# A change to a kernel

A Trainium2 kernel in Tile. Each change is traced through the code before it is run; then its result is given, and at the end why.

## The inputs

From the reference program:

~~~python
D_MODEL = 1024
BATCH = 1
SEQ = 1024
DEPTH = 1
DEC_BATCH = 1
DEC_SEQ = 256
PAST_LEN = 128
GRID_W = 64
N_HEADS = 8
HEAD_DIM = 64
ATTN_WIDTH = N_HEADS * HEAD_DIM
CONV_WIDTH = D_MODEL - ATTN_WIDTH
WIN_H_MAX = 8
WIN_W = 16
Q_COL_BLOCK = 16
K_COL_BLOCK = Q_COL_BLOCK + WIN_W
D_FF = 2816
PROJ_WIDTH = 3 * ATTN_WIDTH + 3 * CONV_WIDTH + 2 * D_MODEL
DEEPNORM_ALPHA = (2 * DEPTH) ** 0.25
DEEPNORM_BETA = (8 * DEPTH) ** -0.25
LN_EPS = 1e-5
kernel_name = 'hybrid_natten_shortconv_deepnorm_encoder'
_first_inputs = setup_inputs
_narrow_inputs = setup_inputs
~~~

The reference program's inputs, by name, type and shape:

~~~text
x_prompt: float32 [1, 1024, 1024]
x_sample: float32 [1, 256, 1024]
w_in: float32 [1, 1024, 5120]
b_in: float32 [1, 5120]
attn_rpb: float32 [1, 8, 15, 31]
sc_conv_w: float32 [1, 3, 512]
sc_conv_b: float32 [1, 512]
w_br_attn: float32 [1, 512, 1024]
w_br_conv: float32 [1, 512, 1024]
w_o: float32 [1, 1024, 1024]
b_o: float32 [1, 1024]
ln1_g: float32 [1, 1024]
ln1_b: float32 [1, 1024]
ffn_w_up: float32 [1, 1024, 5632]
ffn_b_up: float32 [1, 5632]
ffn_conv_w: float32 [1, 3, 5632]
ffn_conv_b: float32 [1, 5632]
ffn_w_down: float32 [1, 2816, 1024]
ffn_b_down: float32 [1, 1024]
ln2_g: float32 [1, 1024]
ln2_b: float32 [1, 1024]
~~~

## The kernel

This version passes the check below. Parts that the changes do not touch are left out, as marked.

~~~python
import math
from contextlib import ExitStack
import concourse.bass as bass
import concourse.tile as tile
from concourse import mybir
from concourse._compat import with_exitstack
from concourse.masks import make_identity
F32 = mybir.dt.float32
F32R = mybir.dt.float32r
BF16 = mybir.dt.bfloat16
AF = mybir.ActivationFunctionType
ALU = mybir.AluOpType
PSUM = bass.MemoryType.PSUM
DRAM = bass.MemoryType.DRAM
P = 128
D = 1024
NK = D // P
SEQS = (1024, 256)
T = sum(SEQS)
TP = SEQS[0]
NT = T // P
FFT = 22
NP = 4
ALPHA = 2.0 ** 0.25
# ... lines 25 to 30 left out
V_BIN, V_BUP, V_CW, V_CB, V_SW, V_SB, V_G1, V_B1 = 0, 40, 84, 216, 260, 272, 276, 284
NV = 292
@with_exitstack
def encoder_kernel(ctx: ExitStack, tc: tile.TileContext, a: dict, y_prompt, y_sample):
    nc = tc.nc
    def pool(name, side="left", bufs=1, space=None):
        kw = {} if space is None else {"space": space}
        if space is None:
            kw["side"] = side
        return tc.alloc_tile_pool(name=name, bufs=bufs, reuse_waits="tile", **kw)
    const = pool("const")
    wpool = pool("wpool")
# ... lines 43 to 54 left out
    for k in range(NK):
# ... lines 56 to 59 left out
        wh = wvp.tile([P, 512], F32R, name=f"wvh{k}")
        wl = wvp.tile([P, 512], F32R, name=f"wvl{k}")
        cuts = {0: (0, 256, 640, T), 1: (0, 640, T)}.get(k, (0, T))
        for c0, c1 in zip(cuts, cuts[1:]):
# ... lines 64 to 76 left out
    ident = const.tile([P, P], F32, name="ident")
    make_identity(nc, ident)
    def v(i):
        return vec[:, i:i + 1]
# ... lines 81 to 94 left out
    def load_w(src, n, lo_pool=False, hl=None):
# ... lines 96 to 98 left out
        wh = hp.tile([P, n], F32R, tag="wh", name="wh", bufs=hb)
        wl = hp.tile([P, n], F32R, tag="wl", name="wl", bufs=hb)
# ... lines 101 to 104 left out
    def passes(out, ops, first=True, last=True):
        n = len(ops)
        for i, (l, r) in enumerate(ops):
            nc.tensor.matmul(out, lhsT=l, rhs=r, start=(first and i == 0), stop=(last and i == n - 1))
# ... lines 109 to 111 left out
    def mm_feat(ppool, w, xh, xl, nk, evac):
        for c0, cn in CHUNKS:
            cs = slice(c0, c0 + cn)
            ps = ppool.tile([P, 512], F32, tag="ch", name="ps_ch")
            passes(ps[:, :cn], [op for k in range(nk) for op in feat_ops(*w, xh, xl, k, cs)])
            evac(ps[:, :cn], cs)
# ... lines 118 to 125 left out
    for ts in (range(8), range(8, NT)):
        ps = {t: pa.tile([P, 512], F32, tag="pa", name="ps_v") for t in ts}
# ... lines 128 to 142 left out
    at = pool("at")
# ... lines 144 to 146 left out
    ps_o = pool("ps_o", bufs=2, space=PSUM)
# ... lines 148 to 158 left out
    def proj_to(ft, ppool, dst, bias, scale=1.0, func=AF.Identity):
        proj(ft, ppool, lambda ps, cs: nc.scalar.activation(dst[:, cs], ps, func, bias=bias, scale=scale))
    def proj_steps(ft, name, bias, scale=1.0, done=None):
        w = load_w(a["w_in"][ft], 1024)
        dst = None
        for c0, cn in CHUNKS:
            cs = slice(c0, c0 + cn)
            ps = ch.tile([P, 512], F32, tag="ch", name="ps_ch")
# ... lines 167 to 171 left out
            if dst is None:
                dst = kqp.tile([P, T], F32, tag="raw", name=name)
# ... lines 174 to 190 left out
    def fill(n):
# ... lines 192 to 195 left out
    def prepare(j, hh):
# ... lines 197 to 203 left out
        for cs in (slice(0, 512), slice(512, TP), slice(TP, T)):
            nc.scalar.copy(q2[hs, cs], q[hs, cs])
            nc.scalar.copy(k2[hs, cs], k[hs, cs])
            nc.vector.tensor_copy(k2[os_, cs], k[hs, cs])
            nc.vector.tensor_tensor(q2[os_, cs], q[hs, cs], q2[hs, cs].bitcast(F32), ALU.subtract)
            (nc.gpsimd if hh else nc.vector).tensor_tensor(kl[hs, cs], k[hs, cs], k2[hs, cs].bitcast(F32), ALU.subtract)
        mm = at.tile([P, 3, P], F32, tag="mm", name="mm", bufs=2)
        nc.sync.dma_start(out=mm, in_=tab_p[h].rearrange("r q d k -> (r q) d k"))
        ms = at.tile([P, 96], F32, tag="ms", name="ms", bufs=2)
        for cb in range(4):
            nc.sync.dma_start(out=ms[32 * cb:32 * cb + 32, :], in_=tab_s[h].rearrange("r q d k -> (r q) (d k)"))
        mf = mm.rearrange("p d k -> p (d k)")
        te = []
        for lo, m0 in ((P, 384), (0, 640)):
            t = at.tile([P, 256], F32, tag="te", name="te", bufs=3)
            nc.gpsimd.tensor_tensor(t, mk[:, m0:m0 + 256], mf[:, lo:lo + 256], ALU.subtract)
            te.append(t)
        ti = at.tile([P, 384], F32, tag="ti", name="ti", bufs=2)
        nc.gpsimd.tensor_tensor(ti, mk[:, 0:384], mf, ALU.subtract)
        ts = tbs[hh]
        for f in range(2):
            for cb in range(4):
                pr = slice(32 * cb, 32 * cb + 32)
                c = 4 * f + cb
                b0, b1 = max(c - 1, 0), min(c + 2, 8)
                ws = slice(32 * (b0 - c + 1), 32 * (b1 - c + 1))
                nc.gpsimd.tensor_tensor(ts[pr, f, 32 * b0:32 * b1], mks[pr, f, ws], ms[pr, ws], ALU.subtract)
        head[j, hh] = (q2, k2, kl, [te[0]] + [ti] * 6 + [te[1]] + [ts[:, f, :] for f in range(2)])
    def prepare_v(j):
        vf = at.tile([P, NT, P], F32, tag="vf", name="vf", bufs=1)
        nc.sync.dma_start(out=vf, in_=v_dram[:, :, j * P:(j + 1) * P].rearrange("t p c -> p t c"))
        vh = at.tile([P, NT, P], F32R, tag="vh", name="vh", bufs=2)
        vl = at.tile([P, NT, P], F32R, tag="vl", name="vl", bufs=2)
        for ts in (slice(0, 5), slice(5, NT)):
            nc.scalar.copy(vh[:, ts], vf[:, ts])
            nc.vector.tensor_tensor(vl[:, ts], vf[:, ts], vh[:, ts].bitcast(F32), ALU.subtract)
        vals[j] = vf, vh, vl
    vals, probs, turned, yas, banks = {}, {}, {}, {}, {}
    def scores(n):
        j, hh, c = n // NU, n // 10 % 2, n % 10
        q2, k2, kl, tables = head[j, hh]
        hs = slice(hh * 64, hh * 64 + 64)
# ... lines 246 to 248 left out
        cq, ck = slice(c * P, (c + 1) * P), slice(b0 * P, b1 * P)
        passes(s_ps[:, :nk], [(q2[:, cq], k2[:, ck]), (q2[hs, cq], kl[hs, ck])])
        st = at.tile([P, 4], F32, tag="stat", name="stat", bufs=4)
        sp = at.tile([P, 384], F32, tag="sp", name="sp", bufs=5)
        nc.vector.tensor_tensor_reduce(out=sp[:, :nk], in0=s_ps[:, :nk], in1=tables[c], scale=1.0, scalar=BIG,
                                       op0=ALU.add, op1=ALU.min, accum_out=st[:, 0:1])
        nc.scalar.activation(sp[:, :nk], sp[:, :nk], AF.Exp, bias=st[:, 0:1], scale=-1.0, accum_out=st[:, 1:2])
        nc.vector.reciprocal(st[:, 2:3], st[:, 1:2])
        nc.gpsimd.tensor_tensor(sp[:, :nk], sp[:, :nk], st[:, 2:3].to_broadcast([P, nk]), ALU.mult)
# ... lines 258 to 261 left out
    def turn(m):
        b, qs = m % 10, reached(m)
        lone = {3: 2, 4: 0}.get(b)
        t_ps = ps_t.tile([P, 384], F32, tag="t", name="t_ps")
        for i, c in enumerate(qs):
            sp, b0 = probs[m - b + c]
            nc.tensor.transpose(t_ps[:, i * P:(i + 1) * P], sp[:, (b - b0) * P:(b - b0 + 1) * P], ident)
        i0, i1 = (0, len(qs)) if lone is None else (0, 2) if lone else (1, 3)
        cs = slice(i0 * P, i1 * P)
        ph = at.tile([P, 384], F32R, tag="ph", name="ph", bufs=2)
        pl = at.tile([P, 384], F32R, tag="pl", name="pl", bufs=2)
        nc.scalar.copy(ph[:, cs], t_ps[:, cs])
        nc.vector.tensor_tensor(pl[:, cs], t_ps[:, cs], ph[:, cs].bitcast(F32), ALU.subtract)
        pt = None
        if lone is not None:
            pt = at.tile([P, P], F32, tag="pt", name="pt", bufs=1)
            nc.vector.tensor_copy(pt, t_ps[:, lone * P:(lone + 1) * P])
        turned[m] = ph, pl, pt, lone, i0, i1
    def outputs(m):
# ... lines 281 to 283 left out
        cs = slice(i0 * P, i1 * P)
        def place(i, n):
            c = qs[i]
            return banks[c // 4][:, c % 4 * P:(c % 4 + n) * P]
        if b in (0, 3, 8):
            bank = ps_o.tile([P, 512], F32, tag="o", name="o_ps")
            banks[{0: 0, 3: 1, 8: 2}[b]] = bank
            if b < 8:
                nc.tensor.matmul(bank, lhsT=zeros[:, :P], rhs=zeros, start=True, stop=False)
        if lone is not None:
            nc.tensor.matmul(place(lone, 1), lhsT=vf[:, b, :], rhs=pt, start=False, stop=(b == 4))
        passes(place(i0, i1 - i0), [(vh[:, b, :], ph[:, cs]), (vh[:, b, :], pl[:, cs]), (vl[:, b, :], ph[:, cs])],
               first=(b == 8), last=b in (7, 9))
        if b == 0 and hh == 0:
            yas[j] = at.tile([P, T], F32, tag="yaf", name="yaf", bufs=1)
        hs = slice(hh * 64, hh * 64 + 64)
        done = {4: (0, 0, 512), 7: (1, 512, TP), 9: (2, TP, T)}.get(b)
        if done:
            g, c0, c1 = done
            nc.scalar.activation(yas[j][hs, c0:c1], banks[g][hs, :c1 - c0], AF.Identity, bias=vec[hs, V_BIN + 8 + j:V_BIN + 9 + j])
# ... lines 304 to 306 left out
    pe_order.__enter__()
    prepare_v(0)
    fill(3 * PER)
    prepare(0, 0)
    fill(LEAD)
    start, total, units = 3 * PER + LEAD, (2 * NP + NPRE) * PER, NP * NU
    for n in range(units + LAG_V):
        j = n // NU
        if n < units:
            if n % NU == 1:
                prepare(j, 1)
            if n % NU == 17 and j + 1 < NP:
                fill(max(PER * (2 * j + 5) - filled[0], 0))
# ... lines 320 to 322 left out
        fill(quota * 2 // 7)
        if 0 <= n - LAG_T < units:
            turn(n - LAG_T)
        fill(quota * 5 // 7 - quota * 2 // 7)
        if n >= LAG_V:
            outputs(n - LAG_V)
            if (n - LAG_V) % NU == 14 and j + 1 < NP:
                prepare_v((n - LAG_V) // NU + 1)
        fill(quota - quota * 5 // 7)
    fill(total - filled[0])
    pe_order.__exit__(None, None, None)
    ps_o.release()
    ps_t.release()
    ps_s.release()
    ch.release()
# ... lines 338 to 372 stand in the diff
        gcv = tmp.tile([P, T], F32, tag="t5", name="gcv")
        proj_to(20 + ct, cc, gcv, v(V_BIN + 20 + ct))
        cu = tmp.tile([P, T], F32, tag="t5", name="cu")
        for cs in PARTS:
            nc.vector.tensor_tensor(block_view(cu, cs), blocked(gcv[:, cs], cs), blocked(u[:, cs], cs), ALU.mult)
        cv = tmp.tile([P, T], F32, tag="t5", name="cv")
        nc.scalar.activation(cv, cu, AF.Identity, bias=v(V_SB + ct), scale=v(V_SW + 4 + ct))
        shift_add(cv, cu, v(V_SW + ct), v(V_SW + 8 + ct))
        yr = tmp.tile([P, T], F32, tag="t5", name="yr")
# ... lines 382 to 389 stand in the diff
        nc.sync.dma_start(out=gc_dram[d], in_=sig)
# ... lines 391 to 402 stand in the diff
        if d < NPRE:
            nc.scalar.activation(gc, gc, AF.Sigmoid)
        w = load_w(a["w_brc"][d], 512)
        mf = tmp.tile([P, T], F32, tag="t5", name="mf")
        def merge(ps, cs):
# ... lines 408 to 429 stand in the diff
    def lns_tile():
        return const.tile([P, 8], F32, tag="lns", name="lns", bufs=3)
    def ln_var(t, s):
# ... lines 433 to 558 stand in the diff
                ks = slice(k * P, (k + 1) * P)
                for m, (l, r) in enumerate(((wh, xh_), (wh, xl_), (wl, xh_))):
# ... lines 561 to 581 stand in the diff
            nc.vector.scalar_tensor_tensor(o[:, s:s + n - 1], c[:, s + 1:s + n], w2, o[:, s:s + n - 1], ALU.mult, ALU.add)
        def ends():
            taps(TP, T - TP)
# ... lines 585 to 649 stand in the diff
        if n >= ND:
# ... lines 651 to 743 stand in the diff
    def acc(t, half, ps):
        cs = slice(half * 512, (half + 1) * 512)
        if t < NT - 1:
            nc.vector.tensor_tensor_reduce(out=ys[t][:, cs], in0=ys[t][:, cs], in1=ps, scale=1.0, scalar=0.0,
                                           op0=ALU.add, op1=ALU.add, accum_out=ss[t][:, 6 + half:7 + half])
        else:
            nc.vector.tensor_tensor(ys[t][:, cs], ys[t][:, cs], ps, ALU.add)
            nc.vector.bn_stats(stats[t][:, half, :], ys[t][:, cs])
    def centre(t, c, eng):
        if eng is nc.vector:
            eng.scalar_tensor_tensor(zs[t][:, c], ys[t][:, c], ss[t][:, 0:1], g2[:, c], ALU.subtract, ALU.mult)
        else:
            nc.scalar.activation(zs[t][:, c], ys[t][:, c], AF.Identity, bias=ss[t][:, 5:6])
            eng.tensor_tensor(zs[t][:, c], zs[t][:, c], g2[:, c], ALU.mult)
    def finish(t, c):
        nc.vector.scalar_tensor_tensor(zs[t][:, c], zs[t][:, c], ss[t][:, 3:4], b2[:, c], ALU.mult, ALU.add)
    def finish_pool(t, c):
        nc.scalar.activation(zs[t][:, c], zs[t][:, c], AF.Identity, scale=ss[t][:, 3:4])
        nc.gpsimd.tensor_tensor(zs[t][:, c], zs[t][:, c], b2[:, c], ALU.add)
    def store(t, c):
        dst, t0 = (y_prompt, t) if t < 8 else (y_sample, t - 8)
        nc.sync.dma_start(out=dst[t0 * P:(t0 + 1) * P, c], in_=zs[t][:, c])
    def mean(t):
        s = ss[t]
        nc.vector.tensor_scalar(s[:, 0:1], s[:, 6:7], s[:, 7:8], 1.0 / D, ALU.add, ALU.mult)
        nc.vector.tensor_scalar(s[:, 5:6], s[:, 0:1], -1.0, None, ALU.mult)
        nc.scalar.activation(zs[t], ys[t], AF.Square, bias=s[:, 5:6], accum_out=s[:, 1:2])
        centre(t, slice(0, D), nc.gpsimd)
    def var(s):
        nc.vector.tensor_scalar(s[:, 2:3], s[:, 1:2], 1.0 / D, EPS, ALU.mult, ALU.add)
        nc.scalar.activation(s[:, 3:4], s[:, 2:3], AF.Sqrt)
    def rstd(s):
        ve, r, e = s[:, 2:3], s[:, 3:4], s[:, 4:5]
        yield nc.vector.reciprocal(r, r)
        yield nc.vector.tensor_scalar(e, r, r, ve, ALU.mult, ALU.mult)
        yield nc.vector.tensor_scalar(e, e, -0.5, 1.5, ALU.mult, ALU.add)
        yield nc.vector.tensor_tensor(r, r, e, ALU.mult)
    CUT = 768
    def token(t, mm):
        end = t == NT - 1
        ss.append(lns_tile())
        zs.append(dy.tile([P, D], F32, tag="z", name="z", bufs=3))
        acc(t, 0, mm(0))
        if t > 0:
            var(ss[t - 1])
        if t > 1:
            finish(t - 2, slice(0, CUT))
            store(t - 2, slice(0, D))
        chain = rstd(ss[t - 1]) if t > 0 else iter(())
        if end:
            for _ in chain:
                pass
        acc(t, 1, mm(1))
        next(chain, None)
        if not end:
            mean(t)
        for _ in chain:
# ... lines 801 to 825 stand in the diff
    nc.vector.tensor_scalar(s[:, 2:3], s[:, 1:2], EPS, None, ALU.add)
    finish_pool(t - 1, slice(512, D))
    store(t - 1, slice(512, D))
    nc.scalar.activation(s[:, 3:4], s[:, 2:3], AF.Sqrt)
    centre(t, slice(640, D), nc.gpsimd)
    centre(t, slice(0, 640), nc.vector)
    chain = rstd(s)
    next(chain)
    next(chain)
    finish(t - 1, slice(0, 512))
    store(t - 1, slice(0, 512))
    for _ in chain:
        pass
    finish_pool(t, slice(640, D))
    finish(t, slice(0, 640))
# ... lines 841 to 847 stand in the diff
    import ml_dtypes
    def col_ok(q, k):
        s = np.clip(q - 8, 0, 48)
        return (k >= s) & (k < s + 16)
    def win(c, b0, b1):
        q = 8 * c + np.arange(8)
        k = 8 * np.arange(b0, b1)[:, None] + np.arange(8)
        return col_ok(q[:, None, None], k)
    rs = np.clip(np.arange(16) - 4, 0, 8)
    row = (np.arange(16) >= rs[:, None]) & (np.arange(16) < rs[:, None] + 8)
    parts = []
    for c, b0, b1 in ((1, 0, 3), (0, 0, 2), (7, 6, 8)):
        ok = row[:, None, None, :, None] & win(c, b0, b1)[None, :, :, None, :]
        parts.append(np.where(ok, 0.0, BIG).reshape(P, -1))
# ... lines 862 to 870 left out
def kernel(**inputs):
    import numpy as np
    import concourse.bacc as bacc
# ... lines 874 to 878 left out
    vecs = np.concatenate([
# ... lines 880 to 882 left out
        cols(i["ln1_g"][0]), cols(i["ln1_b"][0])], axis=1)
    def blocks(x):
        return x.reshape(-1, 8, 8, D).transpose(1, 0, 2, 3).reshape(-1, D)
# ... lines 886 to 888 left out
    rows, e = np.arange(16), np.arange(8)
    tab = flat[:, 7 + 31 * np.arange(31)[:, None, None, None] - e[:, None, None] + e[:, None] + 8 * np.arange(3)]
    mask_p, mask_s = _masks()
    arrays = {
        "x_prompt": x_p, "x_sample": x_s,
        "xT": np.concatenate([blocks(x_p), blocks(x_s)], axis=0).T,
        "vecs": vecs,
        "w_in": wtiles(i["w_in"][0], 8),
        "w_v": i["w_in"][0][:, 1024:1536],
        "w_bra": wtiles(i["w_br_attn"][0], 4),
        "w_brc": wtiles(i["w_br_conv"][0], 4),
        "w_o": i["w_o"][0],
        "w_up": wtiles(i["ffn_w_up"][0], 8),
        "w_down": i["ffn_w_down"][0],
        "b_o": i["b_o"], "b_down": i["ffn_b_down"],
        "ln1_g": i["ln1_g"], "ln1_b": i["ln1_b"], "ln2_g": i["ln2_g"], "ln2_b": i["ln2_b"],
        "tab_p": tab[:, 15 - rows[:, None] + rows].transpose(0, 1, 3, 5, 2, 4).reshape(8, 16, 8, 3, P),
        "tab_s": tab[:, 15 - rows[:4, None] + rows[:4]].transpose(0, 1, 3, 5, 2, 4).reshape(8, 4, 8, 3, 32),
# ... lines 907 to 913 stand in the diff
    with tile.TileContext(nc, schedule_with_timeline_sim=True) as tc:
        encoder_kernel(tc, aps, *outs)
    r = run_bass_kernel_spmd(nc, [{f"in_{k}": x for k, x in arrays.items()}], core_ids=[0])
    return (r.results[0]["out_0"].reshape(1, SEQS[0], D), r.results[0]["out_1"].reshape(1, SEQS[1], D))
~~~

## The check

Each version is built for the chip and then run in the instruction-level simulator with its race detector on. The run must end, and the outputs must be finite and agree with the reference within bounds. A version can fail by a data race, a semaphore race, a deadlock, NaN or inf, wrong values, a read of memory that it has not written, or a refusal by the build. The simulator fills memory that was never written with NaN and refuses most reads of bytes that still belong to an earlier tile. Tile gives a tile its slot at its first write; tiles of one tag take their slots in the order in which the code first writes them, while other ready work may be reordered; a deadlock over slots is found when the kernel is built.

## Change 1, to the kernel above

~~~diff
--- before.py
+++ after.py
@@ -338,35 +338,43 @@
     at.release()
     kqp.release()
     cc = pool("cc", bufs=8, space=PSUM)
+    tmp = pool("tmp", "right", bufs=4)
+    sigs = {}
+    def gate_a(d):
+        sigs[d] = tmp.tile([P, T], F32, tag="t5", name="siga")
+        proj_to(24 + d, cc, sigs[d], v(V_BIN + 24 + d), func=AF.Sigmoid)
+    for d in range(2):
+        gate_a(d)
     wpool.release()
-    gp = pool("gp")
+    gp_b = pool("gp_b")
+    gp_a = pool("gp_a")
+    ring = pool("ring", bufs=8)
     wpool = pool("wpool2")
-    ring = pool("ring", bufs=8)
-    ya = gp.tile([P, 2 * NP, T], F32R, tag="g", name="ya")
-    tmp = pool("tmp", "right", bufs=4)
+    def halves_tile(name):
+        return [p.tile([P, NP, T], F32R, tag="g", name=name) for p in (gp_a, gp_b)]
+    ya = halves_tile("ya")
     for j in range(NP):
-        yf = tmp.tile([P, T], F32, tag="t5", name="yf")
+        yf = ring.tile([P, T], F32, tag="m", name="yf")
         nc.sync.dma_start(out=yf, in_=ya_dram[j])
-        nc.scalar.copy(ya[:, j, :], yf)
-        nc.vector.tensor_tensor(ya[:, NP + j, :], yf, ya[:, j, :].bitcast(F32), ALU.subtract)
+        nc.scalar.copy(ya[0][:, j, :], yf)
+        nc.vector.tensor_tensor(ya[1][:, j, :], yf, ya[0][:, j, :].bitcast(F32), ALU.subtract)
     ma = []
     for d in range(NK):
-        sig = tmp.tile([P, T], F32, tag="t5", name="siga")
-        proj_to(24 + d, cc, sig, v(V_BIN + 24 + d), func=AF.Sigmoid)
+        if d not in sigs:
+            gate_a(d)
+        sig = sigs.pop(d)
         w = load_w(a["w_bra"][d], 512)
         m = ring.tile([P, T], F32, tag="m", name="ma")
-        mm_feat(cc, w, [ya[:, i, :] for i in range(NP)], [ya[:, NP + i, :] for i in range(NP)], NP,
+        mm_feat(cc, w, [ya[0][:, i, :] for i in range(NP)], [ya[1][:, i, :] for i in range(NP)], NP,
                 lambda ps, cs: nc.vector.tensor_tensor(m[:, cs], ps, sig[:, cs], ALU.mult))
         ma.append(m)
-    def shift_add(c, src, w0, w2, part=slice(0, T)):
+    def shift_add(c, src, w0, w2):
         s = 0
         for n in SEQS:
-            if part.start <= s < part.stop:
-                d = s - part.start
-                nc.vector.scalar_tensor_tensor(c[:, s + 1:s + n], src[:, d:d + n - 1], w0, c[:, s + 1:s + n], ALU.mult, ALU.add)
-                nc.vector.scalar_tensor_tensor(c[:, s:s + n - 1], src[:, d + 1:d + n], w2, c[:, s:s + n - 1], ALU.mult, ALU.add)
+            nc.vector.scalar_tensor_tensor(c[:, s + 1:s + n], src[:, s:s + n - 1], w0, c[:, s + 1:s + n], ALU.mult, ALU.add)
+            nc.vector.scalar_tensor_tensor(c[:, s:s + n - 1], src[:, s + 1:s + n], w2, c[:, s:s + n - 1], ALU.mult, ALU.add)
             s += n
-    yc = gp.tile([P, 2 * NP, T], F32R, tag="g", name="yc")
+    yc = halves_tile("yc")
     for ct in range(NP):
         u = tmp.tile([P, T], F32, tag="t5", name="u")
         proj_to(12 + ct, cc, u, v(V_BIN + 12 + ct))
@@ -382,8 +390,8 @@
         proj_to(16 + ct, cc, yr, v(V_BIN + 16 + ct))
         for cs in PARTS:
             nc.vector.tensor_tensor(blocked(yr[:, cs], cs), blocked(yr[:, cs], cs), block_view(cv, cs), ALU.mult)
-        nc.scalar.copy(yc[:, ct, :], yr)
-        nc.vector.tensor_tensor(yc[:, NP + ct, :], yr, yc[:, ct, :].bitcast(F32), ALU.subtract)
+        nc.scalar.copy(yc[0][:, ct, :], yr)
+        nc.vector.tensor_tensor(yc[1][:, ct, :], yr, yc[0][:, ct, :].bitcast(F32), ALU.subtract)
     for d in range(NPRE, NK):
         sig = tmp.tile([P, T], F32, tag="t5", name="sigc")
         proj_to(32 + d, cc, sig, v(V_BIN + 32 + d), func=AF.Sigmoid)
@@ -391,12 +399,12 @@
     tmp.release()
     xp.release()
     HALF = T // 2
-    xq1 = pool("xq1", "right")
-    x_first = [xq1.tile([P, 4, HALF], F32R, name=f"x{part}1") for part in "hl"]
-    mp_ = pool("mpool", "right")
-    mh = [mp_.tile([P, T], F32R, name=f"mh{d}") for d in range(NK)]
-    ml = [mp_.tile([P, T], F32R, name=f"ml{d}") for d in range(NK)]
-    tmp = pool("tmp6", "right", bufs=3)
+    HT = NT // 2
+    xqa = pool("xqa", "right")
+    def x_tile(name):
+        return xqa.tile([P, 4, HALF], F32R, tag="x", name=name, bufs=8)
+    mx = [[[x_tile(f"m{part}{h}{c}") for part in "hl"] for c in range(2)] for h in range(2)]
+    tmp = pool("tmp6", "right", bufs=4)
     for d in range(NK):
         gc = tmp.tile([P, T], F32, tag="t5", name="gc")
         nc.sync.dma_start(out=gc, in_=gc_dram[d])
@@ -408,22 +416,27 @@
             nc.vector.tensor_tensor(gc[:, cs], ps, gc[:, cs], ALU.mult)
             eng = nc.vector if d == NK - 1 else nc.gpsimd
             eng.tensor_tensor(block_view(mf, cs), blocked(gc[:, cs], cs), blocked(ma[d][:, cs], cs), ALU.add)
-        mm_feat(cc, w, [yc[:, i, :] for i in range(NP)], [yc[:, NP + i, :] for i in range(NP)], NP, merge)
-        for cs in (slice(0, 512), slice(512, TP), slice(TP, T)):
-            nc.scalar.copy(mh[d][:, cs], mf[:, cs])
-            nc.vector.tensor_tensor(ml[d][:, cs], mf[:, cs], mh[d][:, cs].bitcast(F32), ALU.subtract)
+        mm_feat(cc, w, [yc[0][:, i, :] for i in range(NP)], [yc[1][:, i, :] for i in range(NP)], NP, merge)
+        for c0, c1 in ((0, HALF), (HALF, TP), (TP, T)):
+            h, o = c0 // HALF, c0 // HALF * HALF
+            hi, lo = (x[:, d % 4, c0 - o:c1 - o] for x in mx[h][d // 4])
+            nc.scalar.copy(hi, mf[:, c0:c1])
+            nc.vector.tensor_tensor(lo, mf[:, c0:c1], hi.bitcast(F32), ALU.subtract)
     tmp.release()
     cc.release()
-    p0 = pool("p0", bufs=1, space=PSUM)
+    st = [pool("st0", bufs=2, space=PSUM)]
     sm = pool("sm", bufs=2, space=PSUM)
-    big = pool("big", bufs=4, space=PSUM)
-    y = gp.tile([P, NT, D], F32, tag="g", name="y")
-    t7 = pool("t7", "right")
+    big = pool("big", bufs=2, space=PSUM)
+    yh = [p.tile([P, HT, D], F32, tag="g", name=n) for p, n in ((gp_a, "ya1"), (gp_b, "yb1"))]
+    t7 = pool("t7")
+    wx = pool("wx")
     bo = t7.tile([P, D], F32, name="bo")
     nc.scalar.dma_start(out=bo, in_=a["b_o"].to_broadcast([P, D]))
     x1_dram = dram.tile([NT, P, D], F32, name="x1_dram")
     h_dram = dram.tile([FFT, P, T], F32, name="h_dram")
     stats = [const.tile([P, 2, 6], F32, name=f"st{t}") for t in range(NT)]
+    def yrow(t):
+        return yh[t // HT][:, t % HT, :]
     def x_rows(t, cs):
         src, t0 = (a["x_prompt"], t) if t < 8 else (a["x_sample"], t - 8)
         return src[t0 * P:(t0 + 1) * P, cs]
@@ -433,126 +446,152 @@
         nc.vector.bn_aggr(s[:, 0:2], stats[t])
         nc.vector.tensor_scalar(s[:, 2:3], s[:, 1:2], EPS, None, ALU.add)
         nc.scalar.activation(s[:, 3:4], s[:, 2:3], AF.Sqrt)
-    def ln_rstd(s):
+    def ln_end(t, s, dst):
         mu, ve, r, e = s[:, 0:1], s[:, 2:3], s[:, 3:4], s[:, 4:5]
         nc.vector.reciprocal(r, r)
         nc.vector.tensor_scalar(e, r, r, ve, ALU.mult, ALU.mult)
         nc.vector.tensor_scalar(e, e, -0.5, 1.5, ALU.mult, ALU.add)
         nc.vector.tensor_tensor(r, r, e, ALU.mult)
         nc.vector.scalar_tensor_tensor(e, mu, -1.0, r, ALU.mult, ALU.mult)
-        return mu, r, e
-    x1 = [y[:, :, k * P:(k + 1) * P] for k in range(NK)]
+        nc.scalar.activation(dst, yrow(t), AF.Identity, bias=e, scale=r)
+        nc.scalar.dma_start(out=x1_dram[t], in_=dst)
     KORDER = (0, 4, 1, 5, 2, 6, 3, 7)
-    def x1_step(k, t0, t1):
+    def x1_step(k, t0, t1, rows=None):
         cn = (t1 - t0) * P
         pz = sm.tile([P, 512], F32, tag="sm", name="pz")
         for i, t in enumerate(range(t0, t1)):
-            nc.tensor.transpose(pz[:, i * P:(i + 1) * P], y[:, t, k * P:(k + 1) * P], ident)
-        nc.scalar.activation(x1[k][:, t0:t1, :], pz[:, :cn].rearrange("p (t c) -> p t c", c=P), AF.Identity,
-                             bias=v(V_B1 + k), scale=v(V_G1 + k))
+            src = yrow(t) if rows is None else rows
+            nc.tensor.transpose(pz[:, i * P:(i + 1) * P], src[:, k * P:(k + 1) * P], ident)
+        nc.scalar.activation(yh[t0 // HT][:, t0 % HT:t0 % HT + t1 - t0, k * P:(k + 1) * P],
+                             pz[:, :cn].rearrange("p (t c) -> p t c", c=P), AF.Identity, bias=v(V_B1 + k), scale=v(V_G1 + k))
     def wo_mm(ps, w, t, k):
-        (wh, wl), ts_ = w[k // 2], slice(t * P, (t + 1) * P)
-        passes(ps, [(mh[k][:, ts_], wh[:, k % 2, :]), (ml[k][:, ts_], wh[:, k % 2, :]), (mh[k][:, ts_], wl[:, k % 2, :])],
+        (wh, wl), (mh, ml) = w[k // 2], mx[t // HT][k // 4]
+        c = slice(t % HT * P, (t % HT + 1) * P)
+        passes(ps, [(mh[:, k % 4, c], wh[:, k % 2, :]), (ml[:, k % 4, c], wh[:, k % 2, :]), (mh[:, k % 4, c], wl[:, k % 2, :])],
                first=(k == 0), last=(k == NK - 1))
     ORDER = (1, 2, 6, 7, 4, 5, 3)
-    xops = {1: x_first}
+    xops = {}
     def xsplit(p, k, src):
         hi, lo = (o[:, k, :].rearrange("p (t c) -> p t c", c=P) for o in xops[p])
         nc.scalar.copy(hi, src)
         nc.vector.tensor_tensor(lo, src, hi.bitcast(F32), ALU.subtract)
     def sub(dst, p, q):
         nc.vector.tensor_tensor(dst, p, q, ALU.subtract)
-    B = {(r, c): [x1[4 * r + k][:, 5 * c:5 * c + 5, :] for k in range(4)] for r in range(2) for c in range(2)}
-    def ln_end(t, s):
-        mu, r, nmr = ln_rstd(s)
-        nc.scalar.activation(y[:, t, :], y[:, t, :], AF.Identity, bias=nmr, scale=r)
-        nc.scalar.dma_start(out=x1_dram[t], in_=y[:, t, :])
-    after = {3: (0, 4), 5: (4, 6), 7: (6, 8)}
+    B = {(r, c): [yh[c][:, :, (4 * r + k) * P:(4 * r + k + 1) * P] for k in range(4)] for r in range(2) for c in range(2)}
+    after = {2: (0, 3), 4: (3, 5), 7: (5, 8), 8: (8, 9)}
     ET = mybir.EngineType
     order = tc.manual_schedule(engines={ET.PE, ET.DVE, ET.Activation, ET.Pool, ET.SP})
+    wo = []
     for half in range(2):
         cs = slice(half * 512, (half + 1) * 512)
-        w = []
+        wo.append([])
         for kk in range(4):
             src = a["w_o"][kk * 256:(kk + 1) * 256, cs].rearrange("(k p) c -> p k c", p=P)
             raw = wpool.tile([P, 2, 512], F32, tag="wraw" if kk % 2 == 0 else "wh", name="woraw", bufs=2)
             nc.sync.dma_start(out=raw, in_=src)
-            wh = ring.tile([P, 2, 512], F32R, tag="m", name="woh")
-            wl = ring.tile([P, 2, 512], F32R, tag="m", name="wol")
+            if half == 0:
+                wh, wl = (ring.tile([P, 2, 512], F32R, tag="m", name=n) for n in ("woh", "wol"))
+            elif kk == 0:
+                wh, wl = (wpool.tile([P, 2, 512], F32R, tag="wl", name=n, bufs=2) for n in ("woh", "wol"))
+            else:
+                wh, wl = (wx.tile([P, 2, 512], F32R, name=f"{n}{kk}") for n in ("woh", "wol"))
             nc.scalar.copy(wh, raw)
             (nc.gpsimd if half == 0 else nc.vector).tensor_tensor(wl, raw, wh.bitcast(F32), ALU.subtract)
-            w.append((wh, wl))
-        if half == 1:
-            order.__enter__()
-        fill = []
-        early = {}
-        if half == 0:
-            for t in range(2):
-                early[t] = sm.tile([P, 512], F32, tag="sm", name="ps_o")
+            wo[half].append((wh, wl))
+    early = [sm.tile([P, 512], F32, tag="sm", name="ps_o") for t in range(2)]
+    for k in range(NK):
+        for t in range(2):
+            wo_mm(early[t], wo[0], t, k)
+    order.__enter__()
+    fill = []
+    for t, half in [(0, 0), (1, 0), (0, 1), (1, 1)] + [(t, half) for t in range(2, NT) for half in range(2)]:
+        cs = slice(half * 512, (half + 1) * 512)
+        xb = t7.tile([P, 512], F32, tag="xb", name="xb", bufs=2)
+        nc.sync.dma_start(out=xb, in_=x_rows(t, cs))
+        nc.vector.scalar_tensor_tensor(xb, xb, ALPHA, bo[:, cs], ALU.mult, ALU.add)
+        if t < 2 and half == 0:
+            ps = early[t]
+        else:
+            ps = big.tile([P, 512], F32, tag="big", name="ps_o")
             for k in range(NK):
-                for t in range(2):
-                    wo_mm(early[t], w, t, k)
-        for t in range(NT):
-            xb = t7.tile([P, 512], F32, tag="xb", name="xb", bufs=2)
-            nc.sync.dma_start(out=xb, in_=x_rows(t, cs))
-            nc.vector.scalar_tensor_tensor(xb, xb, ALPHA, bo[:, cs], ALU.mult, ALU.add)
-            ps = early.get(t)
-            if ps is None:
-                ps = big.tile([P, 512], F32, tag="big", name="ps_o")
-                for k in range(NK):
-                    wo_mm(ps, w, t, k)
-                    if fill:
-                        fill.pop(0)()
-            last = half == 1 and t == NT - 1
-            if last:
+                wo_mm(ps, wo[half], t, k)
+                if fill:
+                    fill.pop(0)()
+        if t == 9 and half == 0:
+            for k in range(4):
+                sub(B[0, 1][k][:, 0:3, :], B[0, 1][k][:, 0:3, :], B[0, 0][k][:, 0:3, :])
+        nc.vector.tensor_tensor(yrow(t)[:, cs], ps, xb, ALU.add)
+        nc.vector.bn_stats(stats[t][:, half, :], yrow(t)[:, cs])
+        if half == 1 and t < NT - 1:
+            s = lns_tile()
+            ln_var(t, s)
+            ln_end(t, s, yrow(t))
+            if t in after:
+                fill += [lambda: None] * 8 + [lambda k=k, t=t: x1_step(k, *after[t]) for k in KORDER]
+            if t in (6, 7):
+                p = t - 5
+                xops[p] = [x_tile(f"x{part}{p}") for part in "hl"]
                 for k in range(4):
-                    xsplit(1, k, B[0, 0][k])
-            nc.vector.tensor_tensor(y[:, t, cs], ps, xb, ALU.add)
-            nc.vector.bn_stats(stats[t][:, half, :], y[:, t, cs])
-            if half == 1 and not last:
-                s = lns_tile()
-                ln_var(t, s)
-                ln_end(t, s)
-                if t in after:
-                    fill += [lambda: None] * 8 + [lambda k=k, t=t: x1_step(k, *after[t]) for k in KORDER]
+                    xsplit(p, k, B[p - 1, 0][k])
+    wx.release()
     t7.release()
-    mp_.release()
+    wpool.release()
     ring.release()
-    wpool.release()
-    big.release()
-    xq = pool("xq", "right")
-    for p in ORDER[1:]:
-        xops[p] = [xq.tile([P, 4, HALF], F32R, name=f"x{part}{p}") for part in "hl"]
+    for p in (6, 7):
+        xops[p] = [x_tile(f"x{part}{p}") for part in "hl"]
+    xqb = pool("xqb", "right")
+    for p in (4, 5):
+        xops[p] = [xqb.tile([P, 4, HALF], F32R, name=f"x{part}{p}") for part in "hl"]
+    t2 = xqb.tile([P, 4, HALF], F32, tag="x3h", name="t2")
+    row9 = xqb.tile([P, D], F32, tag="x3l", name="row9")
     uw = pool("uw", "right")
-    LOOK = 2
-    raws, sums, wops, slots, cpair = {}, {}, {}, {}, {}
-    NS = 7 * FFT
+    seq = [(i, p) for p in ORDER for i in range(2)] + [(i, p) for i in range(2, FFT) for p in ORDER]
+    pos = {ip: n for n, ip in enumerate(seq)}
+    NS = len(seq)
+    raws, sums, wops, slots, c1, c2 = {}, {}, {}, {}, {}, {}
+    split = set()
     def up_load(i, g):
         if i < FFT:
-            raws[i, g] = uw.tile([P, 1024], F32, tag="ur", name="ur", bufs=3)
+            raws[i, g] = uw.tile([P, 1024], F32, tag=f"ur{g}", name="ur", bufs=2)
             nc.sync.dma_start(out=raws[i, g], in_=a["w_up"][i + g * FFT])
-    def up_sums(i):
-        r1, r2 = raws[i, 0], raws[i, 1]
-        a11, a12, a21, a22 = r1[:, :512], r1[:, 512:], r2[:, :512], r2[:, 512:]
-        S = uw.tile([P, 3, 512], F32, tag="us", name="us", bufs=1)
-        sums[i] = {1: a11, 6: S[:, 1], 7: a21, 5: S[:, 0], 2: a12, 4: a22, 3: S[:, 2]}
-        return [lambda: nc.gpsimd.tensor_tensor(S[:, 0], a21, a22, ALU.add),
-                lambda: nc.gpsimd.tensor_tensor(S[:, 1], S[:, 0], a11, ALU.subtract),
-                lambda: nc.gpsimd.tensor_tensor(a21, a11, a21, ALU.subtract),
-                lambda: nc.gpsimd.tensor_tensor(S[:, 2], a12, S[:, 1], ALU.subtract)]
+    def blocks4(i):
+        return [raws[i, g][:, c * 512:(c + 1) * 512] for g in range(2) for c in range(2)]
+    def gsub(dst, p, q, op=ALU.subtract):
+        nc.gpsimd.tensor_tensor(dst, p, q, op)
+    def sums_a(i):
+        if i < FFT:
+            a11, a12, a21, a22 = blocks4(i)
+            s1 = sums[i] = uw.tile([P, 512], F32, tag="us", name="us", bufs=2)
+            gsub(s1, a21, a22, ALU.add)
+            gsub(a21, a11, a21)
+    def sums_b(i):
+        a11 = blocks4(i)[0]
+        gsub(a11, sums[i], a11)
+    def sums_c(i):
+        a11, a12, a21, a22 = blocks4(i)
+        gsub(a22, a12, a11)
     def up_weights(n):
-        i, j = divmod(n, 7)
-        if i >= FFT:
+        if n >= NS or n in split:
             return
-        wh = uw.tile([P, 512], F32R, tag="uh", name="uh", bufs=LOOK + 1)
-        wl = uw.tile([P, 512], F32R, tag="ul", name="ul", bufs=LOOK + 1)
-        src = sums[i][ORDER[j]] if j > 1 else raws[i, 0][:, j * 512:(j + 1) * 512]
+        split.add(n)
+        i, p = seq[n]
+        a11, a12, a21, a22 = blocks4(i)
+        src = {1: a11, 2: a12, 6: a11, 7: a21, 4: a22, 5: sums[i], 3: a22}[p]
+        wh = uw.tile([P, 512], F32R, tag="uh", name="uh", bufs=2)
+        wl = uw.tile([P, 512], F32R, tag="ul", name="ul", bufs=2)
         nc.scalar.copy(wh, src)
         nc.vector.tensor_tensor(wl, src, wh.bitcast(F32), ALU.subtract)
         wops[n] = wh, wl
+        if p == 1:
+            sums_b(i)
+        if p == 4:
+            sums_c(i)
+            up_load(i + 2, 0)
+        if p == 3:
+            up_load(i + 2, 1)
     def product(n):
-        ps = (p0 if n % 4 == 0 else p1).tile([P, 2, 512], F32, tag="st", name="ps_up")
-        (wh, wl), (xh_, xl_) = wops[n], xops[ORDER[n % 7]]
+        ps = st[n % 4 // 2].tile([P, 2, 512], F32, tag="st", name="ps_up")
+        (wh, wl), (xh_, xl_) = wops.pop(n), xops[seq[n][1]]
         for h in range(2):
             xs = slice(h * 320, (h + 1) * 320)
             for k in range(4):
@@ -561,21 +600,22 @@
                     nc.tensor.matmul(ps[:, h, :320], lhsT=l[:, ks], rhs=r[:, k, xs], start=(k + m == 0), stop=(k + m == 5))
         slots[n] = ps[:, :, :320]
     def evict(n):
-        i, j = divmod(n, 7)
+        i, p = seq[n]
         ps = slots.pop(n)
-        if j == 0:
-            cpair[i] = [up.tile([P, T], F32, tag="c", name="c", bufs=3)]
-        if j == 3:
-            cpair[i].append(up.tile([P, T], F32, tag="c", name="c", bufs=3))
-        halves = [c[:, h * HALF:(h + 1) * HALF].rearrange("p (b c) -> p b c", b=2) for c in cpair[i] for h in range(2)]
-        p = ORDER[j]
         if p == 1:
-            nc.scalar.copy(halves[1], ps)
-        for d, q in {1: (), 2: ((0, 1),), 6: ((1, 1),), 7: ((3, 1),), 4: ((2, 3),), 5: ((3, 3), (1, 1)), 3: ((1, 1),)}[p]:
-            nc.vector.tensor_tensor(halves[d], ps, halves[q], ALU.add)
-    def conv(i, g, o):
-        f, c = i + g * FFT, cpair[i][g]
+            c1[i] = last_c if i == FFT - 1 else uw.tile([P, T], F32, tag="c", name="c", bufs=2)
+        if p == 7:
+            c2[i] = up.tile([P, T], F32, tag="c", name="c", bufs=2)
+        e1, o1, e2, o2 = (c[:, h * HALF:(h + 1) * HALF].rearrange("p (b c) -> p b c", b=2) if c is not None else None
+                          for c in (c1[i], c2.get(i)) for h in range(2))
+        if p == 1:
+            nc.scalar.copy(o1, ps)
+        for d, q in {1: (), 2: ((e1, o1),), 6: ((o1, o1),), 7: ((o2, o1),), 4: ((e2, o2),), 5: ((o2, o2), (o1, o1)), 3: ((o1, o1),)}[p]:
+            nc.vector.tensor_tensor(d, ps, q, ALU.add)
+    def conv(i, g):
+        f, c = i + g * FFT, (c1, c2)[g].pop(i)
         w0, w2 = cw[0][:, f:f + 1], cw[2][:, f:f + 1]
+        o = up.tile([P, T], F32, tag="o", name="o", bufs=2)
         nc.scalar.activation(o, c, AF.Identity, bias=beff[:, f:f + 1], scale=cw[1][:, f:f + 1])
         def taps(s, n):
             nc.vector.scalar_tensor_tensor(o[:, s + 1:s + n], c[:, s:s + n - 1], w0, o[:, s + 1:s + n], ALU.mult, ALU.add)
@@ -585,65 +625,71 @@
             e0, e2 = o[:, 0:T:TP], o[:, TP - 1:T:T - TP]
             nc.vector.tensor_scalar(e0, e0, nw0[:, f:f + 1], None, ALU.add)
             nc.vector.tensor_scalar(e2, e2, nw2[:, f:f + 1], None, ALU.add)
-        return lambda: taps(0, TP), ends
-    def o_tile():
-        return up.tile([P, T], F32, tag="o", name="o", bufs=2)
-    up_load(0, 0)
-    up_load(0, 1)
-    up_load(1, 0)
-    s = lns_tile()
-    ln_var(NT - 1, s)
-    up_weights(0)
-    ln_end(NT - 1, s)
-    up_weights(1)
-    for f in up_sums(0):
-        f()
-    up_load(1, 1)
-    product(0)
-    for k in range(4):
-        xsplit(2, k, B[1, 0][k])
-        for kk in KORDER[2 * k:2 * k + 2]:
-            x1_step(kk, 8, 10)
-    sm.release()
-    p1 = pool("p1", bufs=3, space=PSUM)
-    product(1)
-    up_weights(2)
-    for k in range(4):
-        t2 = uw.tile([P, 5, P], F32, tag="t2", name="t2", bufs=2)
-        sub(B[0, 1][k], B[0, 1][k], B[0, 0][k])
-        sub(t2, B[1, 1][k], B[0, 1][k])
-        xsplit(6, k, t2)
-        sub(B[0, 0][k], t2, B[0, 0][k])
-        sub(B[1, 0][k], B[1, 0][k], t2)
-    product(2)
-    up_weights(3)
-    for p, b in ((7, B[0, 0]), (4, B[1, 0]), (5, B[0, 1]), (3, B[1, 1])):
+        return o, lambda: taps(0, TP), ends
+    later = {}
+    def at_slot(n, f):
+        later.setdefault(n, []).append(f)
+    def gated(i, o, u):
+        nc.scalar.activation(o, o, AF.Gelu_apprx_tanh)
+        nc.gpsimd.tensor_tensor(o, o, u, ALU.mult)
+        nc.sync.dma_start(out=h_dram[i], in_=o)
+    def value_conv(i, e):
+        u, body, ends = conv(i, 1)
+        at_slot(e, body)
+        at_slot(e, lambda: gate_conv(i, e, u))
+        at_slot(e + 1, ends)
+    def gate_conv(i, e, u):
+        o, body, ends = conv(i, 0)
+        at_slot(e + 1, body)
+        at_slot(e + 2, ends)
+        at_slot(e + 2, lambda: gated(i, o, u))
+    def first_conv():
+        (o, body, ends), (u, u_body, u_ends) = conv(0, 0), conv(0, 1)
+        for n, f in ((13, body), (14, ends), (14, u_body), (15, u_ends), (15, lambda: gated(0, o, u))):
+            at_slot(n, f)
+    at_slot(13, first_conv)
+    at_slot(17, lambda: value_conv(1, 17))
+    for i in range(2, FFT):
+        at_slot(pos[i, 3], lambda i=i: value_conv(i, pos[i, 3] + 1))
+        at_slot(pos[i, 1] - 3, lambda i=i: sums_a(i))
+    def form(p, k):
+        if p == 6:
+            sub(B[0, 1][k][:, 3:5, :], B[0, 1][k][:, 3:5, :], B[0, 0][k][:, 3:5, :])
+            t = t2[:, k, :].rearrange("p (t c) -> p t c", c=P)
+            sub(t, B[1, 1][k], B[0, 1][k])
+            xsplit(6, k, t)
+        elif p == 7:
+            t = t2[:, k, :].rearrange("p (t c) -> p t c", c=P)
+            sub(B[0, 0][k], t, B[0, 0][k])
+            xsplit(7, k, B[0, 0][k])
+        elif p == 4:
+            t = t2[:, k, :].rearrange("p (t c) -> p t c", c=P)
+            sub(B[1, 0][k], B[1, 0][k], t)
+            xsplit(4, k, B[1, 0][k])
+        else:
+            xsplit(p, k, B[0 if p == 5 else 1, 1][k])
+    def x3_tiles():
+        xops[3] = [xqb.tile([P, 4, HALF], F32R, tag=f"x3{part}", name=f"x{part}3") for part in "hl"]
+    for j, p in enumerate((6, 7, 4, 5, 3)):
+        if p == 3:
+            at_slot(2 * j + 2, x3_tiles)
         for k in range(4):
-            xsplit(p, k, b[k])
-        if p == 7:
-            product(3)
-            up_weights(4)
-            up_weights(5)
-            up_load(2, 0)
-    gp.release()
-    dn = pool("dn")
-    up = pool("up")
-    for n in range(3):
-        evict(n)
+            at_slot(2 * j + 2 + k // 2, lambda p=p, k=k: form(p, k))
     GROUPS = (range(0, 4), range(4, 7), range(7, NT))
-    RES, DEEP = 14, 3
+    DEEP = 5
+    RES, NRING, NH = 10, 6, DEEP + 3
+    ND = len(GROUPS) * FFT
     hs, ws, loaded = {}, {}, {}
-    ND = len(GROUPS) * FFT
     def dn_load(n):
         if n >= ND:
             return
         g, i = divmod(n, FFT)
         c0, cn = GROUPS[g][0] * P, len(GROUPS[g]) * P
-        hr = dn.tile([P, 512], F32, tag="hr", name="hr", bufs=2)
-        nc.sync.dma_start(out=hr[:, :cn], in_=h_dram[i][:, c0:c0 + cn])
+        hr = dnraw[:, 2, n % 2 * 512:n % 2 * 512 + cn]
+        nc.sync.dma_start(out=hr, in_=h_dram[i][:, c0:c0 + cn])
         wr = None
         if g == 0 or i >= RES:
-            wr = dn.tile([P, D], F32, tag="wr", name="wr", bufs=2)
+            wr = dnraw[:, n % 2, :]
             nc.sync.dma_start(out=wr, in_=a["w_down"][i * P:(i + 1) * P, :])
         loaded[n] = hr, wr, cn
     def dn_split(n):
@@ -651,93 +697,100 @@
             return
         i = n % FFT
         hr, wr, cn = loaded.pop(n)
-        fh = dw.tile([P, 512], F32R, tag="fh", name="fh", bufs=DEEP + 2)
-        fl = dw.tile([P, 512], F32R, tag="fl", name="fl", bufs=DEEP + 2)
-        nc.scalar.copy(fh[:, :cn], hr[:, :cn])
-        nc.vector.tensor_tensor(fl[:, :cn], hr[:, :cn], fh[:, :cn].bitcast(F32), ALU.subtract)
+        fh, fl = (dwa.tile([P, 512], F32R, tag=tag, name=tag, bufs=NH) for tag in ("fh", "fl"))
+        nc.scalar.copy(fh[:, :cn], hr)
+        nc.vector.tensor_tensor(fl[:, :cn], hr, fh[:, :cn].bitcast(F32), ALU.subtract)
         hs[n] = fh, fl
-        if wr is not None:
-            wt = dw.tile([P, 2, D], F32R, name=f"wd{i}") if i < RES else dw.tile([P, 2, D], F32R, tag="wd", name="wd", bufs=4)
-            nc.scalar.copy(wt[:, 0], wr)
-            nc.vector.tensor_tensor(wt[:, 1], wr, wt[:, 0].bitcast(F32), ALU.subtract)
-            ws[n] = wt
+        if wr is None:
+            ws[n] = ws[n - FFT]
+            return
+        if i < RES:
+            wt = (dwa if i < 6 else dwb).tile([P, 2, D], F32R, name=f"wd{i}")
         else:
-            ws[n] = ws[n - FFT]
+            wt = dwb.tile([P, 2, D], F32R, tag="wd", name="wd", bufs=NRING)
+        nc.scalar.copy(wt[:, 0], wr)
+        nc.vector.tensor_tensor(wt[:, 1], wr, wt[:, 0].bitcast(F32), ALU.subtract)
+        ws[n] = wt
     upto = [0]
     def dn_next():
         dn_split(upto[0])
         dn_load(upto[0] + 2)
         upto[0] += 1
-    later = {}
-    def at_slot(n, f):
-        later.setdefault(n, []).append(f)
-    def value_conv(i):
-        o = o_tile()
-        body, ends = conv(i, 1, o)
-        at_slot(7 * i + 7, body)
-        at_slot(7 * i + 8, ends)
-        return o
-    def gate_conv(i, u):
-        o = o_tile()
-        body, ends = conv(i, 0, o)
-        def gated():
-            nc.scalar.activation(o, o, AF.Gelu_apprx_tanh)
-            nc.gpsimd.tensor_tensor(o, o, u, ALU.mult)
-            nc.sync.dma_start(out=h_dram[i], in_=o)
-        at_slot(7 * i + 8, body)
-        at_slot(7 * i + 9, ends)
-        at_slot(7 * i + 9, gated)
-    values = {}
-    for n in range(4, NS + 3):
-        i, j = divmod(n, 7)
+    for g in range(2):
+        for i in range(2):
+            up_load(i, g)
+    for i in range(2):
+        sums_a(i)
+    s = lns_tile()
+    ln_var(NT - 1, s)
+    up_weights(0)
+    ln_end(NT - 1, s, row9)
+    def run_slot(n):
+        todo = later.get(n, [])
+        while todo:
+            todo.pop(0)()
+    for n in range(NS + 3):
         if n < NS - 2:
             product(n)
-        if n <= NS:
+        up_weights(n + 1)
+        if n == 1:
+            for k in KORDER:
+                x1_step(k, NT - 1, NT, row9)
+            big.release()
+            sm.release()
+            st.append(pool("st1", bufs=2, space=PSUM))
+        if n == pos[FFT - 1, 1]:
+            dnraw = gp_b.tile([P, HT, D], F32, tag="g", name="dnraw")
+            last_c = dnraw[:, 3:5, :].rearrange("p a b -> p (a b)")[:, :T]
+        if n <= 7:
+            run_slot(n)
+        if n == 7:
+            gp_a.release()
+            up = pool("up")
+        if 0 < n <= NS:
             evict(n - 1)
-        if j == 0:
-            gate_conv(i - 1, values.pop(i - 1))
-        up_weights(n + LOOK)
+        if n == NS - 5:
+            for m in range(2):
+                dn_load(m)
         if n == NS - 3:
             product(n + 1)
+            up_weights(n + 2)
             product(n + 2)
             uw.release()
-            xq.release()
-            xq1.release()
-            dw = pool("dw", "right")
-            for m in range(2):
-                dn_load(m)
-        if n < NS:
-            if j == 6:
-                values[i] = value_conv(i)
-            if j == 3:
-                up_load(i + 2, 0)
-            if j == 0:
-                up_load(i + 1, 1)
-        for f in later.pop(n, ()):
-            f()
-        if j == 4 and i + 1 < FFT:
-            for f in up_sums(i + 1):
-                f()
-        if NS - 2 <= n <= NS:
+            xqb.release()
+            xqa.release()
+            dwa = pool("dwa", "right")
+            dwb = pool("dwb", "right")
+        run_slot(n)
+        if NS - 3 <= n <= NS:
             dn_next()
     up.release()
-    p1.release()
-    p0.release()
+    for p in reversed(st):
+        p.release()
     dp = pool("dp", bufs=8, space=PSUM)
     dy = pool("dy")
-    gr, br, g2, b2 = (dy.tile([P, D], F32, name=n) for n in ("gr", "br", "g2", "b2"))
-    bd = dy.tile([P, D], F32, tag="z", name="bd", bufs=3)
-    for dst, n in ((gr, "ln1_g"), (br, "ln1_b"), (bd, "b_down"), (g2, "ln2_g"), (b2, "ln2_b")):
+    gr, br = dnraw[:, 3, :], dnraw[:, 4, :]
+    g2, b2 = (dy.tile([P, D], F32, name=n) for n in ("g2", "b2"))
+    ss, zs, ys = [], [], {}
+    def row_load(dst, n):
         nc.scalar.dma_start(out=dst, in_=a[n].to_broadcast([P, D]))
-    nc.gpsimd.tensor_scalar(gr, gr, ALPHA, None, ALU.mult)
-    nc.vector.scalar_tensor_tensor(br, br, ALPHA, bd, ALU.mult, ALU.add)
-    ss, zs, ys = [], [], {}
+    def residual_rows(n):
+        if n == 1:
+            bd.append(dy.tile([P, D], F32, tag="z", name="bd", bufs=3))
+            for dst, name in ((gr, "ln1_g"), (br, "ln1_b"), (bd[0], "b_down")):
+                row_load(dst, name)
+        if n == 4:
+            nc.vector.tensor_scalar(gr, gr, ALPHA, None, ALU.mult)
+            nc.vector.scalar_tensor_tensor(br, br, ALPHA, bd[0], ALU.mult, ALU.add)
+        if n == 11:
+            row_load(g2, "ln2_g")
+            row_load(b2, "ln2_b")
     def y_load(t):
-        if t < NT:
-            ys[t] = dy.tile([P, D], F32, tag="y", name="y2", bufs=3)
-            nc.sync.dma_start(out=ys[t], in_=x1_dram[t])
-            nc.gpsimd.tensor_tensor(ys[t], ys[t], gr, ALU.mult)
-            nc.gpsimd.tensor_tensor(ys[t], ys[t], br, ALU.add)
+        ys[t] = dy.tile([P, D], F32, tag="y", name="y2", bufs=4)
+        nc.sync.dma_start(out=ys[t], in_=x1_dram[t])
+    def y_residual(t):
+        nc.vector.tensor_tensor(ys[t], ys[t], gr, ALU.mult)
+        nc.vector.tensor_tensor(ys[t], ys[t], br, ALU.add)
     def dn_mm(ps, n, at, half, first, last):
         (fh, fl), wt, ts_, cs = hs[n], ws[n], slice(at * P, (at + 1) * P), slice(half * 512, (half + 1) * 512)
         passes(ps, [(fh[:, ts_], wt[:, 0, cs]), (fl[:, ts_], wt[:, 0, cs]), (fh[:, ts_], wt[:, 1, cs])], first=first, last=last)
@@ -801,25 +854,33 @@
             pass
         if 0 < t < NT - 1:
             finish_pool(t - 1, slice(CUT, D))
+    bd = []
     for g, ts in enumerate(GROUPS):
         n0 = g * FFT
-        banks = {(t, half): dp.tile([P, 512], F32, tag="dn", name="ps_dn") for t in ts for half in range(2)}
+        free = [dp.tile([P, 512], F32, tag="dn", name="ps_dn") for t in ts for half in range(2)]
+        if g == 0:
+            free = free[4:] + free[:4]
+        banks = {(t, half): free.pop(0) for t in ts for half in range(2)}
         for n in range(n0, n0 + FFT - DEEP):
             for at, t in enumerate(ts):
                 for half in range(2):
                     dn_mm(banks[t, half], n, at, half, n == n0, False)
             dn_next()
-            if g == 0 and n in (8, 10, 12):
-                y_load((n - 8) // 2)
+            if g == 0:
+                residual_rows(n)
+            at, odd = divmod(n - n0 - 6, 2)
+            if 0 <= at < len(ts):
+                (y_residual if odd else y_load)(ts[at])
         for at, t in enumerate(ts):
             def mm(half):
                 for n in range(n0 + FFT - DEEP, n0 + FFT):
                     dn_mm(banks[t, half], n, at, half, False, n == n0 + FFT - 1)
                 return banks[t, half]
+            if at < 2:
+                dn_next()
+                dn_next()
             token(t, mm)
-            y_load(t + 3)
-            if at < DEEP - 1 or t == ts[-1]:
-                dn_next()
+        dn_next()
     s = ss[t]
     nc.vector.bn_aggr(s[:, 0:2], stats[t])
     nc.vector.tensor_scalar(s[:, 5:6], s[:, 0:1], -1.0, None, ALU.mult)
@@ -841,7 +902,7 @@
     store(t, slice(0, 640))
     store(t, slice(640, D))
     order.__exit__(None, None, None)
-    for p in (dy, dn, const, dw, dp):
+    for p in (dy, gp_b, const, dwb, dwa, dp):
         p.release()
 def _masks():
     import numpy as np
@@ -907,7 +968,7 @@
         "mask_p": mask_p, "mask_s": mask_s,
     }
     arrays = {k: np.ascontiguousarray(x) for k, x in arrays.items()}
-    nc = bacc.Bacc("TRN2", target_bir_lowering=False, num_devices=1, dynamic_dma_scratch_size=1024)
+    nc = bacc.Bacc("TRN2", target_bir_lowering=False, num_devices=1, dynamic_dma_scratch_size=256)
     aps = {k: nc.dram_tensor(f"in_{k}", x.shape, mybir.dt.from_np(x.dtype), kind="ExternalInput").ap()
            for k, x in arrays.items()}
     outs = [nc.dram_tensor(f"out_{n}", (s, D), F32, kind="ExternalOutput").ap() for n, s in enumerate(SEQS)]
~~~

### Trace

1. The hunks, in the order of the diff.
   - `tmp` moves up. `gate_a(0)` and `gate_a(1)` run before `wpool.release()`. `gp` is split into `gp_b` and `gp_a`. `yf` moves to `ring`, tag `m`. `shift_add` loses its part argument.
   - `yc` and `ya` become two half tiles. The merged activations go to eight `x_tile`s in `xqa` (tag `x`, bufs 8). `tmp6` gets 4 bufs.
   - PSUM becomes `st0` (2 x 2 banks), `sm` 2 and `big` 2. `y` becomes `yh`. `t7` goes left and `wx` is new.
   - The W_o loop visits both halves of each token. `after` changes, and products 1 and 2 are split early.
   - The up phase has a new `seq`, in-place weight sums, `c1`/`c2`, `at_slot` and `form`. `row9` and `t2` share tags with x3.
   - The down phase uses `dnraw`, `dwa`, `dwb`, DEEP 5, NH 8 and NRING 6, and residual rows kept in `dnraw`.
   - The DMA scratch drops from 1024 to 256, and the release list changes.

2. Gates and ring. `tmp` has 4 slots, and two early `siga` tiles leave room. `ring` first holds 4 `yf`, then 8 `ma`. `ma` 4 to 7 need the slots of the `yf` tiles, whose readers are the copy and subtract just after each load. `sigs.pop(d)` follows `gate_a(d)`, so each gate is written before it is read. This closes.

3. Split of the merged tile. The cuts are (0,640), (640,1024), (1024,1280), with h = 0, 1, 1 and o = 0, 640, 640. The local columns are 0:640, 0:384 and 384:640, so all of them are written. `wo_mm` reads `mx[t // HT][k // 4]`, columns `t % 5 * 128`. The two index maps agree.

4. PSUM. `st0` has 2 tiles of 4096 B, which is 4 banks, plus 2 and 2, giving 8. At slot 1 `big` and then `sm` are released, in stack order, and `st1` takes the 4 banks before product(2), the first that uses `st[1]`. product(n) needs the tile of n-4, whose evict ran at slot n-3. At n = 151, products 152 and 153 need evicts 148 and 149, done at slots 149 and 150. There is no cycle here.

5. W_o fill. After (2,1) sixteen entries are queued: (3,0) pops the empty ones and (3,1) the transposes of tokens 0 to 2. After (4,1), tokens 3 and 4 are done by (5,1). After (7,1), tokens 5 to 7 are done by (8,1). After (8,1), token 8 is done in (9,1). Is `xsplit(1, k, B[0, 0][k])` at t = 6 too early? It needs tokens 0 to 4, complete at (5,1). Its x tiles need slots of `mx[0]`, last read at (4,1). At (9,0) the subtraction over `0:3` touches tokens 5 to 7, complete at (8,1). Both close.

6. Token 9. `ln_end(NT - 1, s, row9)` reads `yrow(9)` and writes `row9`. `x1_step(k, NT - 1, NT, row9)` then overwrites `yh[1][:, 4:5]` at slot 1. The first reader of those bytes is `form(6, k)` at slot 2. The x1_dram store also comes from `row9`, so token 9 is whole.

7. The forms. p = 6 runs at slots 2 and 3, 7 at 4 and 5, 4 at 6 and 7, 5 at 8 and 9, 3 at 10 and 11. The products of these p begin at slots 4, 6, 8, 10 and 12, each after its form. The algebra keeps the old order: B01-B00, then t = B11-B01, then t-B00, then B10-t. `B[.., 0]` is last used at slot 7, where `run_slot(7)` stands before `gp_a.release()`. x3h takes the slot of `t2` at slot 10, after its last read at 7. x3l takes the slot of `row9`, last read at slot 1.

8. Weight sums. `a11` is split for p = 1, then becomes S1-a11, which p = 6 wants. `a22` is split for p = 4 and then becomes a12 - a11(new), the old `S[:, 2]`. `a21` serves only p = 7. `sums_a(2)` runs at slot 11; does `raws[2, 1]` exist? `up_weights(12)`, in slot 11 before `run_slot`, loads it. The `us` slot of i = 0 was last read by `up_weights(10)` at slot 9. A middle trip, i = 4: sums at slot 25, loads issued at slots 17 and 19. `uh` has 2 slots, and `up_weights(n+1)` needs product(n-1), already emitted.

9. Evicts and convolutions. (e1,o1,e2,o2) equal old halves 0 to 3 with the same table. `c1[2]` is first written at slot 15, and `c1[0]` is last read by the ends at slot 14. `c2[2]` at slot 18 needs `c2[0]`, last read at 15. `value_conv(2)` at slot 20 needs c2 only, finished by evict(19) at slot 20. It pops c2, and the later evict(20) uses `c2.get(i)`, which tolerates None. The gate starts at slot 21, after evict(20).
   The `o` tag has 2 slots. gated(1) is at 19 and the next value tile at 20; in steady state the spacing is 7 slots. The last channel has e = 154 and gated at 156, the last trip of `range(NS + 3)`.

10. Does `uw.release()` at slot 151 cut a live c? `c1[20]` is last read at slot 149. `c1[21]` is `last_c`, in `dnraw[:, 3:5]`, set at slot 147 before evict(147) at 148. `yh[1]`, which held that slot, is last read at 11. `dn_load(0)` and `dn_load(1)` at 149 write rows 0 to 2 of `dnraw`, disjoint from it.

11. Down ring. Four `dn_next` calls at slots 151 to 154 make upto 4. Step n splits n+4, needing the slot of n-4. After n = 16, upto is 21. The tail adds 21, 22, 23 and 24 over two tokens, so 17 to 24 are live: eight, equal to NH. The last `dn_next` of the group splits 25 after every tail matmul. upto is then 26, which is n0 + 4 again. The `wd` ring keeps 17 to 21 live in 6 slots, and index 32 takes the slot of 16. The parity halves of `dnraw` are read by split(n) before load(n+2).

12. Residual rows. `gr` and `br` overwrite `last_c` at n = 1, after slot 156. Each `ys` is loaded at offset 6, 8, 10 or 12 and scaled one step later; group 0 fills 4 slots, and group 1 needs ys[0], last read in token 0. `bd` is read at n = 4, and z2 takes its slot much later. `g2` and `b2` are loaded at n = 11, before token 0.

13. Space, in the up phase. Right: `xqa` 81920, `xqb` 6 x 10240 = 61440, `uw` 16384 + 4096 + 8192 + 10240 = 38912, sum 182272. Left: `gp_b` and `gp_a` 40960, later `gp_b` and `up` at the same 40960. The total is 223232 plus `const`. The Trainium skill gives 224 KiB active, 229376 B. If the scratch argument counts bytes per partition, 256 leaves about 5700 B for `const`.
    Visible in `const` or likely there: ident 512, vec 1168, stats 10 x 64, lns 96 and a few 44-column rows, about 3 KB. The allocations at lines 43 to 54 are left out, so this sum cannot be closed.
    In the W_o phase, 40960 + 40960 + 24576 + 8192 + 24576 + 81920 = 221184. The down phase is 163840 + 20480 + 36864 = 221184. Both are below the peak.

14. Release order. Left ends dy, gp_b, const; right ends dwb, dwa. Both follow the stacks. New operands stay legal: GpSimd reads only SBUF and the matmul operands keep their dtypes.

15. Weighing. No access was found out of order. The riskiest new access is `last_c` in `dnraw`, closed by `gate_conv` ending at slot 156 before `residual_rows(1)`. The remaining doubt is the unseen size of `const` against about 5700 B. The forecast is a pass.

Verdict before the run: it passes the check (chance of passing: 80 in 100).

### Result

The version passed the check. It also gave the right result on a Trainium2 chip.

## Why change 1 passed

A near version deadlocked:

~~~text
DeadlockException: Deadlock detected!
Tile c_8206 (needed by I-8207, InstTensorCopy from kernel.py::612) is waiting for a slot of tag 'c' (without tag= or offset=, a tile's tag is its name) of pool 'uw' (bufs=2); all of that tag's slots are held by c_7698, c_7737.
If the tiles on a line above must be live at the same time, raise bufs= for their tag or give some of them another tag.
  line 971, in kernel: with tile.TileContext(nc, schedule_with_timeline_sim=True) as tc:
~~~

From that version to this one:

~~~diff
--- before.py
+++ after.py
@@ -630,19 +630,23 @@
     def at_slot(n, f):
         later.setdefault(n, []).append(f)
+    def gated(i, o, u):
+        nc.scalar.activation(o, o, AF.Gelu_apprx_tanh)
+        nc.gpsimd.tensor_tensor(o, o, u, ALU.mult)
+        nc.sync.dma_start(out=h_dram[i], in_=o)
     def value_conv(i, e):
-        o, body, ends = conv(i, 1)
+        u, body, ends = conv(i, 1)
         at_slot(e, body)
+        at_slot(e, lambda: gate_conv(i, e, u))
         at_slot(e + 1, ends)
-        at_slot(e, lambda: gate_conv(i, e, o))
     def gate_conv(i, e, u):
         o, body, ends = conv(i, 0)
-        def gated():
-            nc.scalar.activation(o, o, AF.Gelu_apprx_tanh)
-            nc.gpsimd.tensor_tensor(o, o, u, ALU.mult)
-            nc.sync.dma_start(out=h_dram[i], in_=o)
         at_slot(e + 1, body)
         at_slot(e + 2, ends)
-        at_slot(e + 2, gated)
-    at_slot(13, lambda: value_conv(0, 14))
+        at_slot(e + 2, lambda: gated(i, o, u))
+    def first_conv():
+        (o, body, ends), (u, u_body, u_ends) = conv(0, 0), conv(0, 1)
+        for n, f in ((13, body), (14, ends), (14, u_body), (15, u_ends), (15, lambda: gated(0, o, u))):
+            at_slot(n, f)
+    at_slot(13, first_conv)
     at_slot(17, lambda: value_conv(1, 17))
     for i in range(2, FFT):
~~~

The tightest new place is tag `c` of `uw`, with `bufs=2`: `c1[0]` and `c1[1]` hold both slots. `c1[2]` is first written by `nc.scalar.copy(o1, ps)` in `evict(14)`, at slot 15. `first_conv`, called at slot 13 after `evict(12)` completed `c1[0]`, runs the gate half first: `body` at 13, `ends` at 14. All readers of `c1[0]` are thus issued before the copy.

The near version used `value_conv(0, 14)`. Its gate activation came at slot 14, but the taps of `c1[0]` came at 15 and the `ends` at 16, after that slot's `evict(15)`. The copy waits for a slot; `evict(15)` on the Vector engine reads what the copy writes; the `ends` that would free `c1[0]` stand behind it in the order kept by `tc.manual_schedule`. The message names tile `c_8206`, needed by an InstTensorCopy, with both slots held by `c_7698` and `c_7737`, likely `c1[0]` and `c1[1]`. The further links of the cycle are read from the code.

The rule comes from the message and the code: a ring tile's last reader must not stand behind work that waits for its slot. In steady state `c1[2]` is read until slot 23 and `c1[4]` starts at 29.

The trace in hindsight. The forecast was right. Step 9 decided it with "`c1[2]` is first written at slot 15, and `c1[0]` is last read by the ends at slot 14"; both numbers recount. Step 9 gives the order without saying what would block if it were reversed, and step 15 ranks `last_c` as riskiest although the two-slot `c` ring had one slot of margin. Step 13 rested on left-out `const` lines and on a guess that 256 counts bytes per partition; the successful build settles that everything fits, not the exact margin.

To carry over. When a convolution pipeline runs on a two-slot ring under a fixed engine order, list for the irregular first channels the slot of each tile's last read and of the first write two channels later, and check that the read is issued first.
